# A change to a kernel

A Trainium2 kernel in Tile. Each change is traced through the code before it is run; then its result is given, and at the end why.

## The inputs

From the reference program:

~~~python
D_MODEL = 1024
BATCH = 1
SEQ = 512
DEPTH = 1
N_MIXERS = 2
D_FF = 4 * D_MODEL
EPS = 1e-6
GLA_HEADS = 4
GLA_DK = D_MODEL // 2
GLA_DV = D_MODEL
GLA_HEAD_K = GLA_DK // GLA_HEADS
GLA_HEAD_V = GLA_DV // GLA_HEADS
GLA_GATE_RANK = 16
GLA_GATE_NORM = 16.0
GLA_CHUNK = 64
GLA_IN = 2 * GLA_DK + 2 * GLA_DV + GLA_GATE_RANK
FOX_HEADS = 16
FOX_HEAD_DIM = D_MODEL // FOX_HEADS
FOX_BLOCK = 128
FOX_IN = 3 * D_MODEL + FOX_HEADS + D_MODEL
GDN_HEAD_K = 128
GDN_HEAD_V = 128
GDN_HEADS = D_MODEL // GDN_HEAD_V
GDN_CONV = 4
GDN_CHUNK = 64
GDN_QK_DIM = GDN_HEADS * GDN_HEAD_K
GDN_V_DIM = GDN_HEADS * GDN_HEAD_V
GDN_CONV_DIM = 2 * GDN_QK_DIM + GDN_V_DIM
ATT_HEAD_DIM = 128
ATT_HEADS = D_MODEL // ATT_HEAD_DIM
ATT_KV_HEADS = 2
ATT_Q_DIM = ATT_HEADS * ATT_HEAD_DIM
ATT_KV_DIM = ATT_KV_HEADS * ATT_HEAD_DIM
IDX_HEADS = 8
IDX_DIM = 64
TOPK_MAX = 256
Q_BLOCK = 128
ROPE_THETA = 500000.0
ROPE_FRACTION = 4
D_FF_2 = 4 * D_MODEL
_drawn_inputs = setup_inputs
def setup_inputs(seed=0):
    out = dict(first_inputs(seed))
    for name, value in second_inputs(seed + 1).items():
        if name != "x":
            out[name + "_2"] = value
    return out
def setup_inputs(seed=0):
    import zlib
    import numpy as np
    out = dict(_drawn_inputs(seed))
    spreads = {}
    factors = {'norm_mix_g_2': 3.689,
     'gdn_norm_g_2': 7.784,
     'q_norm_g_2': 8.0,
     'k_norm_g_2': 8.0,
     'norm_mlp_g_2': 11.252}
    for name, (base, spread) in spreads.items():
        noise = np.random.default_rng([zlib.crc32(name.encode()), seed]).standard_normal(out[name].shape)
        drawn = base * np.exp(spread * noise) if base else spread * noise
        out[name] = __import__('jax').numpy.asarray(drawn.astype(out[name].dtype))
    for name, factor in factors.items():
        out[name] = (out[name] * factor).astype(out[name].dtype)
    return out
~~~

## The kernel

This version passes the check below. Parts that the changes do not touch are left out, as marked.

~~~python
import numpy as np
from contextlib import ExitStack
import concourse.bass as bass
import concourse.tile as tile
from concourse import mybir
F32 = mybir.dt.float32
F32R = mybir.dt.float32r
BF16 = mybir.dt.bfloat16
U8 = mybir.dt.uint8
I32 = mybir.dt.int32
AF = mybir.ActivationFunctionType
OP = mybir.AluOpType
AX = mybir.AxisListType
PSUM = bass.MemoryType.PSUM
DRAM = bass.MemoryType.DRAM
S, D, F = 512, 1024, 4096
NT = S // 128
EPS = 1e-6
def wview(w, r0, nk, c0, nc_):
    return w[r0:r0 + nk * 128, c0:c0 + nc_].rearrange("(k p) c -> p k c", p=128)
class Ctx:
    def __init__(self, tc, stack, consts):
# ... lines 23 to 25 left out
        self.const = self.enter(tc.tile_pool(name="const", bufs=1))
        self.xp = self.enter(tc.tile_pool(name="xp", bufs=1))
        self.hp = self.enter(tc.tile_pool(name="hp", bufs=1))
        self.wp = self.enter(tc.tile_pool(name="wp", bufs=2))
        self.st = self.enter(tc.tile_pool(name="st", bufs=4))
        self.wk = self.enter(tc.tile_pool(name="wk", bufs=2))
        self.sm = self.enter(tc.tile_pool(name="sm", bufs=4))
        self.ps = self.enter(tc.tile_pool(name="ps", bufs=1, space=PSUM))
        self.dram = self.enter(tc.tile_pool(name="dr", bufs=1, space=DRAM))
        self.hT = (self.hp.tile([128, 8, S], F32R, name="hH"), self.hp.tile([128, 8, S], F32R, name="hL"))
        self.eps = {}
        for f in (1, 4):
            self.eps[f] = self.const.tile([128, 1], F32, name="eps%d" % f)
            nc.vector.memset(self.eps[f], f * EPS)
        nc.scalar.activation(self.const.tile([128, 1], F32, name="warm"), self.eps[1], AF.Sqrt)
        self.c, self.consts = {}, consts
    def load_consts(self, names):
        nc = self.nc
        for name in names:
            ap = self.consts[name]
            if name == "gmask":
                f = self.t2("gm")[:, 0:448]
                nc.gpsimd.dma_start(f, ap.rearrange("p l i -> p (l i)"))
                t = self.const.tile([128, 7, 64], U8, name="c_gmask")
                nc.gpsimd.tensor_copy(t.rearrange("p l i -> p (l i)"), f)
            else:
                t = self.const.tile(list(ap.shape), ap.dtype, name="c_" + name)
                nc.gpsimd.dma_start(t, ap)
            self.c[name] = t
    def psum(self, tag="pp", shape=(128, 512)):
        bufs = {"pp": 2, "pt": 2, "pa": 1, "pi": 1, "pr": 2}[tag]
        return self.ps.tile(list(shape), F32, name=tag, tag=tag, bufs=bufs)
    def gain(self, ap, n, eng=None):
        g = self.st.tile([128, n], F32, name="gain", tag="ws")
        (eng or self.nc.gpsimd).dma_start(g, bass.AP(tensor=ap.tensor, offset=ap.offset, ap=[[0, 128], [1, n]]))
        return g
    def split(self, H, L, src, eng=None):
        self.nc.scalar.activation(H, src, AF.Copy)
        if eng is None:
            self.nc.vector.tensor_sub(L, src, H.bitcast(F32))
        else:
            for k in range(src.shape[1]):
                eng.tensor_sub(L[:, k, :], src[:, k, :], H[:, k, :].bitcast(F32))
    def piece(self, w, r0, c0, n=512, eng=None):
        nc = self.nc
        H = self.wp.tile([128, 8, n], F32R, name="wH", tag="wH")
        L = self.wp.tile([128, 8, n], F32R, name="wL", tag="wL")
        for h in range(4):
            s = self.st.tile([128, 2, n], F32, name="ws", tag="ws")
            nc.sync.dma_start(s, wview(w, r0 + 256 * h, 2, c0, n))
            self.split(H[:, 2 * h:2 * h + 2, :], L[:, 2 * h:2 * h + 2, :], s, eng)
        return H, L
    def mm3(self, out, aH, aL, bH, bL, start, stop):
        m = self.nc.tensor.matmul
        m(out, aH, bH, start=start, stop=False)
        m(out, aL, bH, start=False, stop=False)
        m(out, aH, bL, start=False, stop=stop)
    def nat(self, a, W, t, ks=range(8)):
        (aH, aL), (H, L) = a, W
        p = self.psum("pp")
        for k in ks:
            ts = slice(t * 128, t * 128 + 128)
            self.mm3(p, aH[:, k, ts], aL[:, k, ts], H[:, k, :], L[:, k, :], k == ks[0], k == ks[-1])
        return p
    def nat_steps(self, a, W, t):
        (aH, aL), (H, L) = a, W
        p = self.psum("pp")
        ts = slice(t * 128, t * 128 + 128)
        for k in range(8):
            self.mm3(p, aH[:, k, ts], aL[:, k, ts], H[:, k, :], L[:, k, :], k == 0, k == 7)
            yield p
    def tr(self, a, W, m, p=None, ts=slice(0, S)):
        (aH, aL), (H, L) = a, W
        if p is None:
            p = self.psum("pp")
        for k in range(8):
            ms = slice(m * 128, m * 128 + 128)
            self.mm3(p[:, ts], H[:, k, ms], L[:, k, ms], aH[:, k, ts], aL[:, k, ts], k == 0, k == 7)
        return p
    def rstd(self, ss, n, w=1, f=1, ins=False):
        r = self.sm.tile([128, w], F32, name="rs", tag="rs%d" % w)
        i = self.nc.scalar.activation(r, ss, AF.Sqrt, scale=float(f) / n, bias=self.eps[f])
        self.nc.vector.reciprocal(r, r)
        return (r, i.ins) if ins else r
    def rsqrt(self, x, y, t):
        v = self.nc.vector
        v.tensor_scalar(t.bitcast(I32), x.bitcast(I32), 1, None, op0=OP.logical_shift_right)
        v.tensor_scalar(y.bitcast(I32), t.bitcast(I32), -1.0, 1597463007.0, op0=OP.mult, op1=OP.add)
        for _ in range(3):
            v.tensor_mul(t, y, y)
            v.scalar_tensor_tensor(t, t, -0.5, x, op0=OP.mult, op1=OP.mult)
            v.scalar_tensor_tensor(y, t, 1.5, y, op0=OP.add, op1=OP.mult)
    def sumsq(self, src, n, ss=None):
        if ss is None:
            ss = self.sm.tile([128, 1], F32, name="ss", tag="ss")
            j = self.wk.tile([128, 1024], BF16, name="junk", tag="t2", bufs=5)
        else:
            j = self.wk.tile([128, 256], BF16, name="junk2", bufs=1)
        self.nc.scalar.activation(j[:, :n], src, AF.Square, accum_out=ss)
        return ss
    def t2(self, name):
        return self.wk.tile([128, 512], F32, name=name, tag="t2", bufs=5)
    def xtile(self, t):
        return self.xp.tile([128, D], F32, name="x%d" % t, tag="x%d" % t)
    def to_T(self, src, t, b):
        nc, dst = self.nc, self.hT
        p = self.psum("pt")
        for j in range(4):
            nc.tensor.transpose(p[:, j * 128:j * 128 + 128], src[:, j * 128:j * 128 + 128], self.c["ident"])
        ks, ts = slice(4 * b, 4 * b + 4), slice(t * 128, t * 128 + 128)
        pv = p.rearrange("p (j t) -> p j t", j=4)
        self.split(dst[0][:, ks, ts], dst[1][:, ks, ts], pv)
    def norm_T(self, x, gain, t):
        r = self.rstd(self.sumsq(x, D), D)
        xn = []
        for j in (slice(0, 512), slice(512, 1024)):
            xn.append(self.t2("xn"))
            self.nc.vector.scalar_tensor_tensor(xn[-1], x[:, j], r, gain[:, j], op0=OP.mult, op1=OP.mult)
        for b in range(2):
            self.to_T(xn[b], t, b)
def gla(C, x_in, P, done):
    tc, nc = C.tc, C.nc
    hT = C.hT
# ... lines 149 to 151 left out
    with tc.tile_pool(name="gla", bufs=1) as G:
        w_in = P["l0_w_in"]
        def w2k(name, tag):
            return G.tile([128, 4, 128], F32, name=name, tag=tag, bufs={"X": 4, "c2": 14}[tag])
# ... lines 156 to 164 left out
        wup = G.tile([16, 512], F32, name="wup")
        nc.gpsimd.dma_start(wup, P["l0_w_gk_up"])
        bgk = C.const.tile([128, 4], F32, name="bgk")
        nc.gpsimd.dma_start(bgk, P["l0_b_gk"].rearrange("(h p) -> p h", p=128))
        gon = G.tile([128, 256], F32, name="gon")
        ap = P["l0_g_onorm"]
        nc.gpsimd.dma_start(gon, bass.AP(tensor=ap.tensor, offset=ap.offset, ap=[[0, 128], [1, 256]]))
        C.load_consts([n for n in C.consts if n != "ident"])
        gs = C.st.tile([128, 8, 128], F32, name="ws", tag="ws")
        nc.sync.dma_start(gs, wview(w_in, 0, 8, 2960, 128))
        gH = C.wp.tile([128, 8, 128], F32R, name="wH", tag="wH")
        gL = C.wp.tile([128, 8, 128], F32R, name="wL", tag="wL")
# ... lines 177 to 180 left out
        glow = G.tile([16, S], F32, name="glow")
# ... lines 182 to 210 left out
        rg = G.tile([128, NT, D], F32, name="rg")
        def gate(p, j, t):
            r = rg[:, t, j * 512:j * 512 + 512]
            nc.scalar.activation(r, p, AF.Tanh, scale=0.5)
            nc.vector.scalar_tensor_tensor(r, r, 1.0, p, op0=OP.add, op1=OP.mult)
            r2 = r.rearrange("p (h v) -> p h v", h=2)
            nc.gpsimd.tensor_mul(r2, r2, gon[:, None, :].to_broadcast([128, 2, 256]))
        def steps():
            for t in range(NT):
                for p in C.nat_steps(hT, Wv, t):
                    yield
                nc.scalar.activation(v[t][:, 512:1024], p, AF.Copy)
            for j in range(2):
                W = C.piece(w_in, 0, 2048 + 512 * j, eng=nc.gpsimd)
                for t in range(NT):
                    for p in C.nat_steps(hT, W, t):
                        yield
                    gate(p, j, t)
        fill = steps()
        filled = [0]
        def filler(n):
            for _ in range(n):
                filled[0] += 1
                next(fill, None)
        acc = [w2k("acc", "c2") for h in range(4)]
        qe, kn = [], []
        eb = G.tile([128, 4, 4], F32, name="eb")
        def halves(x, l):
            return x.rearrange("p c (n o s) -> p c n o s", o=2, s=1 << l)
        def exponents(h, l):
            s = 1 << l
            bl = halves(b[h], l)
            ref = bl[:, :, :, 0, s - 1:s].to_broadcast([128, 4, 64 // s, s])
            X = w2k("X", "X")
            Xl = halves(X, l)
            nc.vector.tensor_sub(Xl[:, :, :, 0, :], ref, bl[:, :, :, 0, :])
            nc.vector.tensor_sub(Xl[:, :, :, 1, :], bl[:, :, :, 1, :], ref)
            nc.scalar.activation(X, X, AF.Exp, scale=1.0 / 16.0)
            return X
        def factors(X, h, l):
            Xl = halves(X, l)
            for o, src in ((0, k), (1, q)):
                nc.vector.tensor_mul(Xl[:, :, :, o, :], Xl[:, :, :, o, :], halves(src[h], l)[:, :, :, o, :])
# ... lines 254 to 266 left out
        def place(p, h, l):
            n, s = 64 >> l, 1 << l
            if l > 4:
                for i in range(n):
                    ks = slice(2 * s * i, 2 * s * i + s)
                    nc.scalar.activation(halves(acc[h], l)[ks, :, i, 1, :],
                                         p.rearrange("p (c n s) -> p c n s", c=4, s=s)[ks, :, i, :], AF.Copy)
                return
            m = C.c["gmask"][:, l, :].rearrange("p (n s) -> p n s", s=s)
            nc.vector.copy_predicated(halves(acc[h], l)[:, :, :, 1, :],
                                      m[:, None].to_broadcast([128, 4, 64 // s, s]),
                                      p.rearrange("p (c n s) -> p c n s", c=4, s=s))
        def diagonal(h):
            p = C.psum("pa")
            for c in range(NT):
                nc.tensor.matmul(p[:, c * 128:c * 128 + 128], k[h][:, c, :], q[h][:, c, :], start=True, stop=True)
            nc.vector.tensor_mul(acc[h], p.rearrange("p (c i) -> p c i", c=4),
                                 C.c["ident"][:, None, :].to_broadcast([128, 4, 128]))
# ... lines 285 to 319 left out
        Wo = [C.piece(P["l0_w_out"], 0, 0), C.piece(P["l0_w_out"], 0, 512)]
        st = G.tile([128, 4, 256], F32, name="state")
        x1 = []
        def recur(c):
            ss = C.sm.tile([128, 4], F32, name="ss4", tag="ss4")
# ... lines 325 to 371 left out
def mlp(C, x, w1, w2, done):
    tc, nc = C.tc, C.nc
    hT = C.hT
    with tc.tile_pool(name="mlp", bufs=14) as M:
        def up(qn):
            u = []
            for j in range(2):
                W = C.piece(w1, 0, qn * 1024 + j * 512)
# ... lines 380 to 384 left out
                for m in range(4):
# ... lines 386 to 388 left out
                    H = M.tile([128, 512], F32R, name="uH")
                    L = M.tile([128, 512], F32R, name="uL")
# ... lines 391 to 396 left out
        def down(qn, u):
            for j in range(2):
                H, L = C.piece(w2, qn * 1024, j * 512)
                for t in range(NT):
                    p = C.psum("pp")
                    ts = slice(t * 128, t * 128 + 128)
                    for k in range(8):
                        C.mm3(p, u[k][0][:, ts], u[k][1][:, ts], H[:, k, :], L[:, k, :], k == 0, k == 7)
                    xs = x[t][:, j * 512:j * 512 + 512]
                    nc.vector.tensor_add(xs, p, xs)
                    if qn == 3:
                        done(t, j)
# ... lines 409 to 413 left out
FILL = -3.4028235e38
NEG = -3.0e38
class Hybrid:
    def __init__(self, C, P, H):
        self.C, self.P, self.H = C, P, H
# ... lines 419 to 421 left out
        def bc(name, ap, n, pool=H):
            t = pool.tile([128, n], F32, name=name)
            nc.gpsimd.dma_start(t, bass.AP(tensor=ap.tensor, offset=ap.offset, ap=[[0, 128], [1, n]]))
            return t
        self.bc = bc
        self.gg = bc("gg", P["gdn_norm_g_2"], 128)
        self.al = H.tile([128, 2], F32, name="al")
# ... lines 429 to 434 left out
        self.cw = H.tile([128, 4, 24], F32, name="cw")
        nc.vector.tensor_scalar(self.cw.rearrange("p j b -> p (j b)"), p[:, 0:96], 0.5, None, op0=OP.mult)
        self.m = [None] * NT
    def h512(self, t, w):
        return t.rearrange("p (h d) -> p h d", d=w)
    def small(self):
        C, nc, H = self.C, self.nc, self.H
        s1 = C.st.tile([128, 8, 128], F32, name="ws", tag="ws")
        nc.sync.dma_start(s1, wview(self.w, 0, 8, 6160, 128))
        s2 = C.st.tile([128, 8, 16], F32, name="ws", tag="ws")
        nc.sync.dma_start(s2, wview(self.w, 0, 8, 4096, 16))
        gH, gL = (self.A.tile([128, 8, 128], F32R, name="gw", tag="sm", bufs=2) for _ in range(2))
# ... lines 447 to 450 left out
        self.T = self.A.tile([128, S], F32, name="T")
# ... lines 452 to 455 left out
        self.sN = self.A.tile([128, NT, 128], F32, name="sN")
        nc.vector.tensor_copy(self.sN.rearrange("p t c -> p (t c)"), p)
        self.iw = H.tile([128, NT, 8], F32, name="iw")
        nc.vector.tensor_scalar(self.iw, self.sN[:, :, 104:112], 8.0 ** -0.5 * 64.0 ** -0.5, None, op0=OP.mult)
    def decays(self):
        C, nc, H = self.C, self.nc, self.H
        T = p = self.T
# ... lines 463 to 477 left out
        self.gcd = C.dram.tile([8, 512], F32, name="gcd")
        nc.gpsimd.dma_start(self.gcd[:, :], T[g8, :])
        gl = H.tile([128, 4], F32, name="gl")
        nc.vector.tensor_copy(gl[g8, :], T[g8, :].rearrange("p (c t) -> p c t", c=4)[:, :, 127])
        gld = C.dram.tile([1, 32], F32, name="gld")
        nc.gpsimd.dma_start(gld.rearrange("o (h c) -> (o h) c", h=8), gl[g8, :])
        glb = H.tile([128, 8, 4], F32, name="glb")
# ... lines 485 to 489 left out
        self.gc = H.tile([128, NT, 8], F32, name="gc")
        nc.vector.tensor_copy(self.gc, pv[:, :, 64:72])
        self.beta = H.tile([128, NT, 8], F32, name="beta")
        nc.vector.tensor_scalar(self.beta, pv[:, :, 96:104], 0.5, 0.5, op0=OP.mult, op1=OP.add)
        self.egc = H.tile([128, NT, 8], F32, name="egc")
        nc.scalar.activation(self.egc, self.gc, AF.Exp)
        nc.vector.tensor_scalar(self.egc, self.egc, -1.0, None, op0=OP.mult)
        self.edl = H.tile([128, NT, 8], F32, name="edl")
        nc.vector.tensor_sub(self.edl, glb.rearrange("p h c -> p c h"), self.gc)
        nc.scalar.activation(self.edl, self.edl, AF.Exp)
        self.egl = H.tile([128, 8, 4], F32, name="egl")
        nc.scalar.activation(self.egl, glb, AF.Exp)
    def rope(self, x, cos, sin, half, eng):
        nh = x.shape[1]
        a = self.A.tile([128, 8, 2, half], F32, name="ra%d" % half, tag="ra", bufs=1)[:, 0:nh]
        b = self.A.tile([128, 8, 2, half], F32, name="rb%d" % half, tag="rb", bufs=1)[:, 0:nh]
        x2 = x[:, :, 0:2 * half].rearrange("p h (o d) -> p h o d", o=2)
        eng.tensor_mul(a, x2, cos[:, None, None, :].to_broadcast([128, nh, 2, half]))
        for o in range(2):
            eng.tensor_mul(b[:, :, o, :], x2[:, :, 1 - o, :], sin[:, o:o + 1, :].to_broadcast([128, nh, half]))
        eng.tensor_add(x2, a, b)
    def rope_i(self, x, t):
        self.rope(x, self.C.c["cosi"][:, t, :], self.C.c["sini"][:, t, :, :], 8, self.nc.vector)
    def rope_a(self, x, t):
        self.rope(x, self.C.c["cosa"][:, t, :], self.C.c["sina"][:, t, :, :], 16, self.nc.vector)
    def index_q(self, W, t):
        C, nc = self.C, self.nc
        if t == 1:
            self.iqT = self.A.tile([128, 4, S], F32, name="iqT", tag="q8", bufs=2)
        x = self.A.tile([128, 512], F32, name="nq", bufs=2)
        nc.scalar.activation(x, C.nat(C.hT, W, t), AF.Copy)
        self.rope_i(self.h512(x, 64), t)
        p = C.psum("pt")
        for j in range(4):
            nc.tensor.transpose(p[:, j * 128:j * 128 + 128], x[:, j * 128:j * 128 + 128], C.c["ident"])
        nc.scalar.activation(self.iqT[:, :, t * 128:t * 128 + 128], p.rearrange("p (j t) -> p j t", j=4), AF.Copy)
    def index_k(self):
        C, nc = self.C, self.nc
        self.ikT = self.A.tile([128, S], F32, name="ikT")
        p = C.psum("pt")
        for t in range(NT):
            x = self.A.tile([128, 2, 64], F32, name="ik", bufs=2)
            nc.vector.tensor_copy(x[:, 0, :], self.sN[:, t, 0:64])
            self.rope_i(x[:, 0:1, :], t)
            nc.vector.tensor_copy(x[:, 1, :], x[:, 0, :])
            nc.tensor.transpose(p[:, t * 128:t * 128 + 128], x.rearrange("p a d -> p (a d)"), C.c["ident"])
        nc.scalar.activation(self.ikT, p, AF.Copy)
    def score(self, t):
        C, nc = self.C, self.nc
        n = t * 128 + 128
        w = self.A.tile([128, S], F32, name="score", bufs=3)[:, 0:n]
        for h in range(8):
# ... lines 542 to 545 left out
            r = self.A.tile([128, S], F32, name="ir", bufs=2)[:, 0:n]
# ... lines 547 to 554 left out
    def select(self, t, w):
        C, nc = self.C, self.nc
        n = t * 128 + 128
        for _ in range(16):
            m8 = C.sm.tile([128, 8], F32, name="m8", tag="m8")
            nc.vector.max(m8, w)
            nc.vector.match_replace(w, m8, w, FILL)
            yield
        mb = self.A.tile([128, S], BF16, name="mb", tag="mb%d" % t)[:, 0:n]
        nc.vector.tensor_scalar(mb, w, FILL, -1.0e30, op0=OP.not_equal, op1=OP.mult)
        self.mb[t] = mb
    def headnorm(self, p, nh, gain, t, out, c0):
        C, nc = self.C, self.nc
        n = nh * 128
        pv = self.h512(p[:, 0:n], 128)
        x = self.A.tile([128, 512], F32, name="nq", bufs=2)
        xv = self.h512(x[:, 0:n], 128)
        ss = C.sm.tile([128, 4], F32, name="ss4", tag="ss4")
# ... lines 573 to 583 left out
    def att_kv(self, W, t):
        C, nc = self.C, self.nc
        if t == 0:
            self.KT = self.A.tile([128, 2, S], F32, name="KT")
            self.V = self.A.tile([128, NT, 256], F32, name="V")
        p = C.nat(C.hT, W, t)
        nc.scalar.activation(self.V[:, t, :], p[:, 256:512], AF.Copy)
        self.headnorm(p, 2, self.kg, t, self.KT, 0)
    def att_q(self, W, kv, t):
        C = self.C
        if t == 0:
            self.QT[kv] = self.A.tile([128, 4, S], F32, name="QT", tag="q8", bufs=2)
        self.headnorm(C.nat(C.hT, W, t), 4, self.qg, t, self.QT[kv], 0)
    def attend(self, t, kv):
        C, nc = self.C, self.nc
        n = t * 128 + 128
        sc = 128.0 ** -0.5
        sums = C.sm.tile([128, 4], F32, name="sums", tag="sums")
        po = C.psum("pi")
        for j in range(4):
            p = C.psum("pr")
            nc.tensor.matmul(p[:, 0:n], self.QT[kv][:, j, t * 128:t * 128 + 128], self.KT[:, kv, 0:n], start=True, stop=True)
            se = self.A.tile([128, 2, S], F32, name="sm", tag="sm", bufs=2)
            s, e = se[:, 0, 0:n], se[:, 1, 0:n]
            mx = C.sm.tile([128, 1], F32, name="mx", tag="mx")
# ... lines 609 to 617 left out
        r = C.sm.tile([128, 4], F32, name="rsum", tag="rsum")
# ... lines 619 to 625 left out
    def gate_first(self, W, t):
        C = self.C
        self.m[t] = C.xtile(t)
        self.nc.scalar.activation(self.m[t][:, 0:512], C.nat(C.hT, W, t), AF.Copy, scale=0.5)
    def gate_second(self, W, t):
        C, nc = self.C, self.nc
        g = self.A.tile([128, 512], F32, name="nq", bufs=2)
        nc.scalar.activation(g, C.nat(C.hT, W, t), AF.Tanh, scale=0.5)
        ms = self.m[t][:, 512:1024]
        nc.vector.scalar_tensor_tensor(ms, g, 1.0, ms, op0=OP.add, op1=OP.mult)
    def conv(self, p, blk, out):
        nc = self.nc
        w = self.cw
        u = self.C.t2("u")
        nc.scalar.activation(u, p, AF.Copy)
        nc.scalar.activation(out, p, AF.Copy, scale=w[:, 3, blk:blk + 1])
        for d in (1, 2, 3):
            nc.vector.scalar_tensor_tensor(out[:, d:], u[:, 0:S - d], w[:, 3 - d, blk:blk + 1], out[:, d:],
                                           op0=OP.mult, op1=OP.add)
        nc.scalar.activation(u, out, AF.Tanh)
        nc.vector.scalar_tensor_tensor(out, u, 1.0, out, op0=OP.add, op1=OP.mult)
    def to_nat(self, xT, tag="pt"):
        p = self.C.psum(tag)
        for c in range(NT):
            cs = slice(c * 128, c * 128 + 128)
            self.nc.tensor.transpose(p[:, cs], xT[:, cs], self.C.c["ident"])
        return p
    def sq4(self, p, ss):
        for c in range(NT):
            self.C.sumsq(p[:, c * 128:c * 128 + 128], 128, ss[:, c:c + 1])
    def g2(self, name, bufs):
        return self.B.tile([128, S], F32, name=name, tag=name, bufs=bufs)
    def bcol(self, c):
        return c[:, :, None].to_broadcast([128, NT, 128])
    def gdn_decay(self, h):
        C, nc = self.C, self.nc
        gcb = C.t2("gcb")
        nc.sync.dma_start(gcb, self.gcd[h:h + 1, :].to_broadcast([128, S]))
        Dm = self.g2("qk", 4)
        for t in range(NT):
            cs = slice(t * 128, t * 128 + 128)
            nc.vector.scalar_tensor_tensor(Dm[:, cs], gcb[:, cs], self.gc[:, t, h:h + 1], C.c["dmask"],
                                           op0=OP.subtract, op1=OP.min)
        nc.scalar.activation(Dm, Dm, AF.Exp)
        qd = self.g2("qd", 4)
        nc.scalar.activation(qd, gcb, AF.Exp)
        return dict(qk=Dm, qd=qd, h=h)
    def gdn_k(self, p, hd):
        C, nc = self.C, self.nc
        h = hd["h"]
        kT = hd["kT"] = self.g2("kT", 4)
        self.conv(p, 8 + h, kT)
        pA = C.psum("pa")
        for t in range(NT):
            cs = slice(t * 128, t * 128 + 128)
            nc.tensor.matmul(pA[:, cs], kT[:, cs], kT[:, cs], start=True, stop=True)
        pn = self.to_nat(kT)
        c = hd["c"] = self.B.tile([128, 2, 4], F32, name="cc", bufs=5)
        self.sq4(pn, c[:, 0])
        nc.vector.tensor_scalar(c[:, 0], c[:, 0], EPS, None, op0=OP.add)
        nc.vector.reciprocal(c[:, 1], c[:, 0])
        nc.vector.tensor_mul(c[:, 1], c[:, 1], self.beta[:, :, h])
        AT = hd["AT"] = self.AT[h // 2 % 2][:, 512 * (h % 2):512 * (h % 2) + 512]
        for t in range(NT):
            cs = slice(t * 128, t * 128 + 128)
            nc.vector.scalar_tensor_tensor(AT[:, cs], pA[:, cs], c[:, 1, t:t + 1], hd["qk"][:, cs],
                                           op0=OP.mult, op1=OP.mult)
        kd = hd["kd"] = self.g2("kd", 4)
        for t in range(NT):
            cs = slice(t * 128, t * 128 + 128)
            nc.scalar.activation(kd[:, cs], pn[:, cs], AF.Copy, scale=self.edl[:, t, h:h + 1])
    def gdn_q(self, p, hd):
        C, nc = self.C, self.nc
        qT = C.t2("qT")
        self.conv(p, hd["h"], qT)
        pQ = C.psum("pa")
        for t in range(NT):
            cs = slice(t * 128, t * 128 + 128)
            nc.tensor.matmul(pQ[:, cs], hd["kT"][:, cs], qT[:, cs], start=True, stop=True)
        nc.vector.tensor_mul(hd["qk"], pQ, hd["qk"])
        nc.gpsimd.tensor_mul(hd["qd"], qT, hd["qd"])
        self.sq4(self.to_nat(qT), self.ssq[:, hd["h"]])
    def gdn_v(self, p, hd):
        C, nc = self.C, self.nc
        vT = C.t2("vT")
        self.conv(p, 16 + hd["h"], vT)
        y = C.sm.tile([128, 4], F32, name="ny", tag="ny")
        x = hd["c"][:, 0]
        C.rsqrt(x, y, C.sm.tile([128, 4], F32, name="nt", tag="nt"))
        nc.vector.tensor_mul(y, y, x)
        bv = hd["bv"] = self.g2("bv", 4)
        nc.vector.tensor_mul(self.h512(bv, 128), self.h512(self.to_nat(vT), 128), self.bcol(y))
    def substitute(self, pair):
        C, nc, B = self.C, self.nc, self.B
        eng = nc.vector
        da = C.dram.tile([32, 32, 32], F32, name="da", tag="da", bufs=2)
        AT = self.AT[pair[0]["h"] // 2 % 2].rearrange("p (c t) -> p c t", c=8)
        for b in range(4):
            bs = slice(32 * b, 32 * b + 32)
            nc.sync.dma_start(da[8 * b:8 * b + 8].rearrange("c j i -> j c i"), AT[bs, :, bs])
        blk = self.blk[pair[0]["h"] // 2 % len(self.blk)]
        nc.sync.dma_start(blk.rearrange("p j i -> p (j i)"),
                          da.rearrange("b j i -> b (j i)")[None].to_broadcast([4, 32, 1024]))
        T, tmp, Uo = self.T3
        eng.tensor_copy(T, C.c["eye8"])
        for j in range(31):
            n = 31 - j
            eng.tensor_mul(tmp[:, 0:n], blk[:, j, j + 1:, None].to_broadcast([128, n, 8]),
                           T[:, j:j + 1, :].to_broadcast([128, n, 8]))
            eng.tensor_sub(T[:, j + 1:], T[:, j + 1:], tmp[:, 0:n])
        eng.tensor_copy(Uo, T.rearrange("p i c -> p c i"))
        du = C.dram.tile([32, 4, 8, 32], F32, name="du", tag="du", bufs=2)
        nc.sync.dma_start(du.rearrange("b o k i -> o b (k i)"), Uo.rearrange("p k i -> p (k i)"))
        U = self.U[pair[0]["h"] // 2 % len(self.U)]
        for b in range(4):
            bs = slice(32 * b, 32 * b + 32)
            nc.sync.dma_start(U[bs, :, bs], du[8 * b:8 * b + 8].rearrange("c o k i -> (o k) c i"))
        for i, hd in enumerate(pair):
            hd["U"] = U[:, 4 * i:4 * i + 4, :]
    def invert(self, hd):
        C, nc, B = self.C, self.nc, self.B
        AT = self.h512(hd["AT"], 128)
        U = hd["U"]
        pi = ("pi", "pa")[hd["h"] % 2]
        p = C.psum(pi)
        for c in range(4):
            nc.tensor.transpose(p[:, c * 128:c * 128 + 128], U[:, c, :], C.c["ident"])
        Tm = B.tile([128, S], F32, name="Tm", bufs=2)
# ... lines 754 to 756 left out
        a = [slice(32 * b, 32 * b + 32) for b in range(4)]
        p = C.psum(pi)
        pv = p[:, 0:128].rearrange("p (c k) -> p c k", c=4)
        for c in range(4):
            m(pv[a[1], c], AT[a[0], c, a[1]], Tm[a[0], c, a[0]], start=True, stop=True)
            m(pv[a[3], c], AT[a[2], c, a[3]], Tm[a[2], c, a[2]], start=True, stop=True)
        Q = self.Q[hd["h"] % 2]
# ... lines 764 to 779 left out
        Q = self.Q[hd["h"] % 2]
# ... lines 781 to 786 left out
    def recur(self, hd, c):
        C, nc, B = self.C, self.nc, self.B
        h = hd["h"]
        if c == 0:
            hd["st"] = B.tile([128, 128], F32, name="st", bufs=3)
            hd["o"] = self.g2("o", 2)
        st = hd["st"]
        cs = slice(c * 128, c * 128 + 128)
        p = C.psum("pr")
        if c:
            nc.tensor.matmul(p[:, 0:128], hd["kT"][:, cs], st, start=True, stop=True)
            y = B.tile([128, 128], F32, name="y", bufs=2)
            nc.vector.scalar_tensor_tensor(y, p[:, 0:128], self.egc[:, c, h:h + 1], hd["bv"][:, cs],
                                           op0=OP.mult, op1=OP.add)
        else:
            y = hd["bv"][:, cs]
        nc.tensor.matmul(p[:, 128:256], hd["U"][:, c, :], y, start=True, stop=True)
        v2 = B.tile([128, 128], F32, name="v2", bufs=2)
        nc.scalar.activation(v2, p[:, 128:256], AF.Copy, scale=hd["c"][:, 1, c:c + 1])
        if c < NT - 1:
            nc.tensor.matmul(p[:, 384:512], hd["kd"][:, cs], v2, start=True, stop=True)
        po = p[:, 256:384]
        nc.tensor.matmul(po, hd["qk"][:, cs], v2, start=True, stop=(c == 0))
        if c:
            nc.tensor.matmul(po, hd["qd"][:, cs], st, start=False, stop=True)
        if c == 0:
            nc.vector.tensor_copy(st, p[:, 384:512])
# ... lines 814 to 816 left out
        C.sumsq(po, 128, self.sso[:, h, c:c + 1])
        nc.vector.tensor_copy(hd["o"][:, cs], po)
    def zgate(self, W, j, t):
        C, nc = self.C, self.nc
        js = slice(512 * j, 512 * j + 512)
        p = C.nat(C.hT, W, t)
        Z = C.t2("Z")
        nc.scalar.activation(Z, p, AF.Tanh, scale=0.5)
        nc.vector.scalar_tensor_tensor(Z, Z, 1.0, p, op0=OP.add, op1=OP.mult)
        zv = self.h512(Z, 128)
        nc.gpsimd.tensor_mul(zv, zv, self.gg[:, None, :].to_broadcast([128, 4, 128]))
        nc.sync.dma_start(self.zd[t][:, js], Z)
    def agate(self, W, j, t):
        C, nc = self.C, self.nc
        js = slice(512 * j, 512 * j + 512)
        Z = C.t2("Zl")
        nc.sync.dma_start(Z, self.zd[t][:, js])
        g = C.t2("ga")
        nc.scalar.activation(g, C.nat(C.hT, W, t), AF.Tanh, scale=0.5)
        nc.vector.scalar_tensor_tensor(Z, g, 1.0, Z, op0=OP.add, op1=OP.mult)
        return Z
    def outnorm(self, j):
        C, nc = self.C, self.nc
        hs = slice(4 * j, 4 * j + 4)
        f = self.B.tile([128, 3, 4, NT], F32, name="f", bufs=2)
        x, y = f[:, 0], f[:, 1]
        nc.vector.tensor_scalar(x, self.ssq[:, hs], EPS, 128.0 * 128.0 * EPS, op0=OP.add, op1=OP.mult)
        nc.vector.tensor_add(x, x, self.sso[:, hs])
        nc.vector.tensor_scalar(x, x, 16.0 / 128.0, None, op0=OP.mult)
        C.rsqrt(x, y, f[:, 2])
        return y
    def merge(self, j, t, y, Z, last):
        C, nc = self.C, self.nc
        js = slice(512 * j, 512 * j + 512)
        a = C.t2("am")
        nc.sync.dma_start(a, self.ad[t][:, js])
        o = C.t2("om")
        n = 512 - 128 * len(last)
        nc.sync.dma_start(o[:, 0:n], self.od[t][:, 512 * j:512 * j + n])
        for h in range(4):
            hs = slice(h * 128, h * 128 + 128)
            src = o[:, hs] if h * 128 < n else last[h - n // 128]["o"][:, t * 128:t * 128 + 128]
            nc.vector.scalar_tensor_tensor(o[:, hs], src, y[:, h, t:t + 1], Z[:, hs], op0=OP.mult, op1=OP.mult)
        nc.vector.tensor_add(o, o, a)
        C.to_T(o, t, j)
    def piece2(self, c0, c1):
        C, nc = self.C, self.nc
        H = C.wp.tile([128, 8, 512], F32R, name="wH", tag="wH")
        L = C.wp.tile([128, 8, 512], F32R, name="wL", tag="wL")
        for j, c in ((0, c0), (1, c1)):
            for h in range(2):
                s = C.st.tile([128, 4, 256], F32, name="ws", tag="ws")
                nc.sync.dma_start(s, wview(self.w, 512 * h, 4, c, 256))
                d = (slice(None), slice(4 * h, 4 * h + 4), slice(256 * j, 256 * j + 256))
                C.split(H[d], L[d], s, nc.gpsimd)
        return H, L
    def gdn(self):
        C, nc, hT, w = self.C, self.nc, self.C.hT, self.w
        x = [C.xtile(t) for t in range(NT)]
        self.AT = x[1:3]
        self.blk = [x[3].rearrange("p (j i) -> p j i", j=32)]
        self.T3 = [x[0][:, 256 * i:256 * i + 256].rearrange("p (a b) -> p a b", b=b) for i, b in enumerate((8, 8, 32))]
        self.Q = [x[0][:, 768:1024].rearrange("p (a b) -> p a b", b=64), self.B.tile([128, 4, 64], F32, name="Q")]
        self.od = C.dram.tile([NT, 128, D], F32, name="od")
        self.ssq = self.H.tile([128, 8, 4], F32, name="ssq")
        self.sso = self.H.tile([128, 8, 4], F32, name="sso")
        self.zd = C.dram.tile([NT, 128, D], F32, name="zd")
        self.U = [self.B.tile([128, 2 * NT, 128], F32, name="U%d" % i) for i in range(2)]
# ... lines 885 to 889 left out
        def proj(s):
            i = order.index(s)
            if i % 2 == 0:
                Wq[i // 2] = self.piece2(*[cols[n[0]] + 256 * int(n[1]) for n in order[i:i + 2]])
            return (C.tr(hT, Wq[i // 2], 2 * (i % 2) + j) for j in range(2))
        hd = {}
        def pair(g):
            return hd[2 * g], hd[2 * g + 1]
        def R(g):
            for x in pair(g):
                self.invert(x)
            for c in range(NT):
                for x in pair(g):
                    self.recur(x, c)
            if g < 3:
                for x in pair(g):
                    h = x["h"]
                    nc.sync.dma_start(self.od[:, :, h * 128:h * 128 + 128].rearrange("c p d -> p c d"),
                                      self.h512(x["o"], 128))
        def K(g):
            for h in (2 * g, 2 * g + 1):
                hd[h] = self.gdn_decay(h)
            for p, x in zip(proj("k%d" % g), pair(g)):
                self.gdn_k(p, x)
            self.substitute(pair(g))
        def Q(g):
            for p, x in zip(proj("q%d" % g), pair(g)):
                self.gdn_q(p, x)
        def V(g):
            for p, x in zip(proj("v%d" % g), pair(g)):
                self.gdn_v(p, x)
        def gates(c):
            return C.piece(w, 0, c, eng=nc.gpsimd)
        def Z(j, *ts):
            for t in ts:
                self.zgate(Wz[j], j, t)
        def G(*ts):
            for t in ts:
                nc.sync.dma_start(self.zd[t][:, 0:512], self.agate(W, 0, t))
        Wz = {}
        K(0)
        Wz[0] = gates(3072)
        Z(0, 0, 1)
        K(1)
        Z(0, 2, 3)
        Q(0)
        V(0)
        R(0)
        K(2)
        Wz[1] = gates(3584)
        Z(1, 0, 1)
        Q(1)
        Z(1, 2, 3)
        V(1)
        R(1)
        K(3)
        Q(2)
        W = gates(6232)
        G(0, 1)
        V(2)
        R(2)
        G(2, 3)
        Q(3)
        V(3)
        with self.tc.high_priority():
            R(3)
        W = gates(6744)
        Wo = [C.piece(self.P["w_out_2"][0], 0, 512 * j) for j in range(2)]
        y = [self.outnorm(j) for j in range(2)]
        out = []
        for t in range(NT):
            out.append(C.xtile(t))
            nc.gpsimd.dma_start(out[t], self.xd[t])
            self.merge(1, t, y[1], self.agate(W, 1, t), pair(3))
            z = C.t2("Zm")
            nc.sync.dma_start(z, self.zd[t][:, 0:512])
            self.merge(0, t, y[0], z, [])
        for j in range(2):
            for t in range(NT):
                xs = out[t][:, j * 512:j * 512 + 512]
                nc.vector.tensor_add(xs, C.nat(hT, Wo[j], t), xs)
                if j:
                    self.done(out[t], t)
        return out
    def run(self):
        C, nc, tc = self.C, self.nc, self.tc
        w, hT = self.w, C.hT
        with tc.tile_pool(name="att", bufs=1) as self.A:
            self.qg = self.bc("qg", self.P["q_norm_g_2"], 128, self.A)
            self.kg = self.bc("kg", self.P["k_norm_g_2"], 128, self.A)
            self.QT, self.mb = [None, None], [C.c["cmask"], None, None, None]
            W = C.piece(w, 0, 5648)
            Wk = C.piece(w, 0, 5136)
            for f, X, t in ((self.index_q, W, 1), (self.index_q, W, 2), (self.att_kv, Wk, 0), (self.att_kv, Wk, 1),
                            (self.index_q, W, 3), (self.att_kv, Wk, 2)):
                f(X, t)
            self.small()
            self.att_kv(Wk, 3)
            self.index_k()
            def columns(c):
                return C.piece(w, 0, c, eng=nc.gpsimd)
            sc = [None] + [self.score(t) for t in range(1, NT)]
            def rounds():
                for t in range(1, NT):
                    yield from self.select(t, sc[t])
            sel = rounds()
            def select(n):
                for _ in range(n):
                    next(sel, None)
            select(4)
            Wq, Wg = columns(4112), columns(7256)
            for q, t in ((1, 0), (1, 1), (0, 0), (1, 2), (0, 1), (1, 3), (0, 2), (0, 3)):
                if q:
                    self.att_q(Wq, 0, t)
                else:
                    self.gate_first(Wg, t)
                select(4)
            Wq, Wg = columns(4624), columns(7768)
            for t in range(NT):
                self.att_q(Wq, 1, t)
                select(4)
            with tc.issue_after(self.sqrt):
                for t in range(NT):
                    nc.scalar.activation(self.m[t][:, 0:512], self.m[t][:, 0:512], AF.Tanh)
                for kv in range(2):
                    for t in range(NT):
                        self.attend(t, kv)
                    if not kv:
                        self.decays()
                for t in range(NT):
                    self.gate_second(Wg, t)
            self.ad = C.dram.tile([NT, 128, D], F32, name="ad")
            for t in range(NT):
                nc.sync.dma_start(self.ad[t], self.m[t])
        with tc.tile_pool(name="gdn", bufs=1) as self.B:
            return self.gdn()
        return self.o
def hybrid(C, x, P, done):
    with C.tc.tile_pool(name="hy", bufs=1) as H:
        return hybrid_in(C, x, P, H, done)
def hybrid_in(C, x, P, H, done):
    nc = C.nc
    xd = C.dram.tile([NT, 128, D], F32, name="xd")
    for t in range(NT):
        nc.gpsimd.dma_start(xd[t], x[t])
    hy = Hybrid(C, P, H)
    hy.xd, hy.done = xd, done
    return hy.run()
def rope_consts(rot):
    half = rot // 2
    inv = (500000.0 ** (-np.arange(0, rot, 2, dtype=np.float32) / np.float32(rot)).astype(np.float64)).astype(np.float32)
    ang = np.arange(S, dtype=np.float32)[:, None] * inv[None, :]
    c, s = np.cos(ang), np.sin(ang)
    c = c.reshape(NT, 128, half).transpose(1, 0, 2)
    s = np.stack([-s, s], 1).reshape(NT, 128, 2, half).transpose(1, 0, 2, 3)
    return np.ascontiguousarray(c), np.ascontiguousarray(s)
def gla_masks():
    j = np.arange(128)[:, None]
    out = np.zeros((128, 7, 64), np.float32)
    for l in range(7):
        s = 1 << l
        n, r = np.divmod(np.arange(64), s)
        out[:, l, :] = (j // (2 * s) == n[None, :]) & (j % (2 * s) < s)
    return out
# ... lines 1054 to 1066 left out
def kernel_body(tc, out, consts, P):
    nc = tc.nc
    with ExitStack() as stack:
        C = Ctx(tc, stack, consts)
        def norm_for(gain):
            g = []
            def done(x, t):
                if not g:
                    g.append(C.gain(P[gain], D))
                C.norm_T(x, g[0], t)
            return done
        x = gla(C, P["x"], P, norm_for("l0_norm_ffn"))
        fin, mix = [], []
        def after_first(t, j):
            if j == 0:
                return
            if not fin:
                fin.append(C.gain(P["final_norm"], D))
                mix.append(C.gain(P["norm_mix_g_2"], D))
            xt = x[t]
            r = C.rstd(C.sumsq(xt, D), D)
            nc.vector.scalar_tensor_tensor(xt, xt, r, fin[0], op0=OP.mult, op1=OP.mult)
            C.norm_T(xt, mix[0], t)
# ... lines 1090 to 1092 left out
        def store(t, j):
            js = slice(j * 512, j * 512 + 512)
            nc.sync.dma_start(ov[:, t, js], x[t][:, js])
        mlp(C, x, P["w_mlp_up_2"][0], P["w_mlp_down_2"][0], store)
_INS = ["x", "l0_norm_mix", "l0_w_in", "l0_w_gk_up", "l0_b_gk", "l0_g_onorm", "l0_w_out", "l0_norm_ffn",
        "l0_w_ff1", "l0_w_ff2", "final_norm", "norm_mix_g_2", "w_in_2", "conv_w_2", "a_log_2", "dt_bias_2",
        "gdn_norm_g_2", "q_norm_g_2", "k_norm_g_2", "w_out_2", "norm_mlp_g_2", "w_mlp_up_2", "w_mlp_down_2"]
def kernel(**inputs):
# ... lines 1101 to 1104 left out
    def dram(name, a):
        arrays[name] = a = np.ascontiguousarray(a)
        return nc.dram_tensor(name, a.shape, mybir.dt.from_np(a.dtype), kind="ExternalInput").ap()
    P = {n: dram(f"in_{n}_dram", inputs[n]) for n in _INS}
    consts = {n: dram(f"const_{n}", a) for n, a in host_consts().items()}
    out = nc.dram_tensor("out_0_dram", (1, S, D), F32, kind="ExternalOutput").ap()
# ... lines 1111 to 1115 left out
~~~

## The check

Each version is built for the chip and then run in the instruction-level simulator with its race detector on. The run must end, and the outputs must be finite and agree with the reference within bounds. A version can fail by a data race, a semaphore race, a deadlock, NaN or inf, wrong values, a read of memory that it has not written, or a refusal by the build. The simulator fills memory that was never written with NaN and refuses most reads of bytes that still belong to an earlier tile. Tile gives a tile its slot at its first write; tiles of one tag take their slots in the order in which the code first writes them, while other ready work may be reordered; a deadlock over slots is found when the kernel is built. The race detector takes semaphore waits and drains, with what follows from them, as order. Queue order serves between TensorE's matmuls and transposes, except in the row-tile case below; on another engine it does not order a compute instruction's write after an earlier compute instruction's read, whatever the distance. It also counts as data races, when nothing orders them, two engines on one PSUM bank and 32-partition quadrant, reads included; two matmuls from different row tiles of one tiling mode into one bank and quadrant; and two Pool instructions in which different Q7 cores both read or both write the same 16 partitions, the cores being counted from each operand's start partition. A wait on an engine's compute instruction covers its earlier compute instructions. Most reads of SBUF or PSUM bytes last written under another tensor's name are refused, padding included.

## Change 1, to the kernel above

~~~diff
--- before.py
+++ after.py
@@ -80,12 +80,13 @@
         m(out, aH, bH, start=start, stop=False)
         m(out, aL, bH, start=False, stop=False)
         m(out, aH, bL, start=False, stop=stop)
-    def nat(self, a, W, t, ks=range(8)):
+    def nat(self, a, W, t, ks=range(8), p=None):
         (aH, aL), (H, L) = a, W
-        p = self.psum("pp")
+        if p is None:
+            p = self.psum("pp")
         for k in ks:
             ts = slice(t * 128, t * 128 + 128)
-            self.mm3(p, aH[:, k, ts], aL[:, k, ts], H[:, k, :], L[:, k, :], k == ks[0], k == ks[-1])
+            self.mm3(p, aH[:, k, ts], aL[:, k, ts], H[:, k, :], L[:, k, :], k == 0, k == 7)
         return p
     def nat_steps(self, a, W, t):
         (aH, aL), (H, L) = a, W
@@ -688,8 +689,9 @@
         AT = hd["AT"] = self.AT[h // 2 % 2][:, 512 * (h % 2):512 * (h % 2) + 512]
         for t in range(NT):
             cs = slice(t * 128, t * 128 + 128)
-            nc.vector.scalar_tensor_tensor(AT[:, cs], pA[:, cs], c[:, 1, t:t + 1], hd["qk"][:, cs],
-                                           op0=OP.mult, op1=OP.mult)
+            i = nc.vector.scalar_tensor_tensor(AT[:, cs], pA[:, cs], c[:, 1, t:t + 1], hd["qk"][:, cs],
+                                               op0=OP.mult, op1=OP.mult)
+        hd["AT_ins"] = i.ins
         kd = hd["kd"] = self.g2("kd", 4)
         for t in range(NT):
             cs = slice(t * 128, t * 128 + 128)
@@ -702,7 +704,7 @@
         for t in range(NT):
             cs = slice(t * 128, t * 128 + 128)
             nc.tensor.matmul(pQ[:, cs], hd["kT"][:, cs], qT[:, cs], start=True, stop=True)
-        nc.vector.tensor_mul(hd["qk"], pQ, hd["qk"])
+        hd["qk_ins"] = nc.vector.tensor_mul(hd["qk"], pQ, hd["qk"]).ins
         nc.gpsimd.tensor_mul(hd["qd"], qT, hd["qd"])
         self.sq4(self.to_nat(qT), self.ssq[:, hd["h"]])
     def gdn_v(self, p, hd):
@@ -715,17 +717,19 @@
         nc.vector.tensor_mul(y, y, x)
         bv = hd["bv"] = self.g2("bv", 4)
         nc.vector.tensor_mul(self.h512(bv, 128), self.h512(self.to_nat(vT), 128), self.bcol(y))
-    def substitute(self, pair):
-        C, nc, B = self.C, self.nc, self.B
-        eng = nc.vector
-        da = C.dram.tile([32, 32, 32], F32, name="da", tag="da", bufs=2)
+    def blocks_out(self, pair):
+        C, nc = self.C, self.nc
+        da = pair[0]["da"] = C.dram.tile([32, 32, 32], F32, name="da", tag="da", bufs=2)
         AT = self.AT[pair[0]["h"] // 2 % 2].rearrange("p (c t) -> p c t", c=8)
         for b in range(4):
             bs = slice(32 * b, 32 * b + 32)
             nc.sync.dma_start(da[8 * b:8 * b + 8].rearrange("c j i -> j c i"), AT[bs, :, bs])
-        blk = self.blk[pair[0]["h"] // 2 % len(self.blk)]
-        nc.sync.dma_start(blk.rearrange("p j i -> p (j i)"),
-                          da.rearrange("b j i -> b (j i)")[None].to_broadcast([4, 32, 1024]))
+    def blocks_in(self, pair):
+        self.nc.sync.dma_start(self.blk.rearrange("p j i -> p (j i)"),
+                               pair[0]["da"].rearrange("b j i -> b (j i)")[None].to_broadcast([4, 32, 1024]))
+    def substitute(self, pair):
+        C, nc, blk = self.C, self.nc, self.blk
+        eng = nc.vector
         T, tmp, Uo = self.T3
         eng.tensor_copy(T, C.c["eye8"])
         for j in range(31):
@@ -845,7 +849,7 @@
         nc.vector.tensor_scalar(x, x, 16.0 / 128.0, None, op0=OP.mult)
         C.rsqrt(x, y, f[:, 2])
         return y
-    def merge(self, j, t, y, Z, last):
+    def merge(self, j, t, y, Z, last=()):
         C, nc = self.C, self.nc
         js = slice(512 * j, 512 * j + 512)
         a = C.t2("am")
@@ -858,7 +862,7 @@
             src = o[:, hs] if h * 128 < n else last[h - n // 128]["o"][:, t * 128:t * 128 + 128]
             nc.vector.scalar_tensor_tensor(o[:, hs], src, y[:, h, t:t + 1], Z[:, hs], op0=OP.mult, op1=OP.mult)
         nc.vector.tensor_add(o, o, a)
-        C.to_T(o, t, j)
+        return o
     def piece2(self, c0, c1):
         C, nc = self.C, self.nc
         H = C.wp.tile([128, 8, 512], F32R, name="wH", tag="wH")
@@ -874,7 +878,7 @@
         C, nc, hT, w = self.C, self.nc, self.C.hT, self.w
         x = [C.xtile(t) for t in range(NT)]
         self.AT = x[1:3]
-        self.blk = [x[3].rearrange("p (j i) -> p j i", j=32)]
+        self.blk = x[3].rearrange("p (j i) -> p j i", j=32)
         self.T3 = [x[0][:, 256 * i:256 * i + 256].rearrange("p (a b) -> p a b", b=b) for i, b in enumerate((8, 8, 32))]
         self.Q = [x[0][:, 768:1024].rearrange("p (a b) -> p a b", b=64), self.B.tile([128, 4, 64], F32, name="Q")]
         self.od = C.dram.tile([NT, 128, D], F32, name="od")
@@ -911,7 +915,10 @@
                 hd[h] = self.gdn_decay(h)
             for p, x in zip(proj("k%d" % g), pair(g)):
                 self.gdn_k(p, x)
-            self.substitute(pair(g))
+            self.blocks_out(pair(g))
+        def solve(g, after):
+            with self.tc.issue_after(after):
+                self.substitute(pair(g))
         def Q(g):
             for p, x in zip(proj("q%d" % g), pair(g)):
                 self.gdn_q(p, x)
@@ -925,51 +932,69 @@
                 self.zgate(Wz[j], j, t)
         def G(*ts):
             for t in ts:
-                nc.sync.dma_start(self.zd[t][:, 0:512], self.agate(W, 0, t))
+                nc.sync.dma_start(self.zd[t][:, 0:512], self.merge(0, t, y0, self.agate(W, 0, t)))
         Wz = {}
         K(0)
+        self.blocks_in(pair(0))
         Wz[0] = gates(3072)
         Z(0, 0, 1)
         K(1)
+        solve(0, hd[3]["AT_ins"])
         Z(0, 2, 3)
         Q(0)
+        self.blocks_in(pair(1))
         V(0)
         R(0)
         K(2)
+        solve(1, hd[4]["AT_ins"])
         Wz[1] = gates(3584)
         Z(1, 0, 1)
         Q(1)
         Z(1, 2, 3)
+        self.blocks_in(pair(2))
         V(1)
         R(1)
+        y0 = self.outnorm(0)
         K(3)
+        solve(2, hd[7]["AT_ins"])
         Q(2)
         W = gates(6232)
-        G(0, 1)
+        G(0)
         V(2)
+        self.blocks_in(pair(3))
+        G(1)
         R(2)
-        G(2, 3)
         Q(3)
+        solve(3, hd[6]["qk_ins"])
         V(3)
         with self.tc.high_priority():
             R(3)
+        G(2, 3)
         W = gates(6744)
-        Wo = [C.piece(self.P["w_out_2"][0], 0, 512 * j) for j in range(2)]
-        y = [self.outnorm(j) for j in range(2)]
+        Wo = C.piece(self.P["w_out_2"][0], 0, 0)
+        Zs = []
+        for t in range(NT):
+            Zs.append(self.agate(W, 1, t))
+            om = C.t2("om")
+            nc.sync.dma_start(om, self.zd[t][:, 0:512])
+            C.to_T(om, t, 0)
+        y1 = self.outnorm(1)
+        ps = [C.psum(n) for n in ("pp", "pp", "pa", "pi")]
+        for t in range(NT):
+            C.nat(hT, Wo, t, range(4), ps[t])
         out = []
         for t in range(NT):
             out.append(C.xtile(t))
             nc.gpsimd.dma_start(out[t], self.xd[t])
-            self.merge(1, t, y[1], self.agate(W, 1, t), pair(3))
-            z = C.t2("Zm")
-            nc.sync.dma_start(z, self.zd[t][:, 0:512])
-            self.merge(0, t, y[0], z, [])
-        for j in range(2):
-            for t in range(NT):
-                xs = out[t][:, j * 512:j * 512 + 512]
-                nc.vector.tensor_add(xs, C.nat(hT, Wo[j], t), xs)
-                if j:
-                    self.done(out[t], t)
+            C.to_T(self.merge(1, t, y1, Zs[t], pair(3)), t, 1)
+        for t in range(NT):
+            C.nat(hT, Wo, t, range(4, 8), ps[t])
+            nc.vector.tensor_add(out[t][:, 0:512], ps[t], out[t][:, 0:512])
+        Wo = C.piece(self.P["w_out_2"][0], 0, 512)
+        for t in range(NT):
+            xs = out[t][:, 512:1024]
+            nc.vector.tensor_add(xs, C.nat(hT, Wo, t), xs)
+            self.done(out[t], t)
         return out
     def run(self):
         C, nc, tc = self.C, self.nc, self.tc
~~~

### Trace

**Step 1. Hunks in order.**
- `nat` gains `p=None`. Its start and stop become `k == 0` and `k == 7`.
- `gdn_k` and `gdn_q` record `AT_ins` and `qk_ins`.
- `substitute` is cut into `blocks_out` (AT to DRAM tile `da`, bufs=2), `blocks_in` (`da` to `blk`, which is x[3]) and the solve on T3, which is x[0].
- `merge` gets `last=()` and returns `o` (tag `t2`) instead of calling `to_T`.
- `self.blk` becomes one view instead of a one-element list.
- `K` ends in `blocks_out`. `solve` wraps `substitute` in `issue_after`.
- `G` now merges half 0 and stores the result in `zd[t][:, 0:512]`. `G(2, 3)` moves after `R(3)`.
- The tail holds four gates `Zs` (tag `t2`), four PSUM tiles `ps` (pp, pp, pa, pi), and output weight pieces loaded one at a time.

**Step 2. `nat` flags.** With the default `ks=range(8)`, `ks[0]` is 0 and `ks[-1]` is 7, so every old caller is unchanged. With `range(4)`, k=0 starts and nothing stops. With `range(4, 8)`, nothing starts and k=7 stops. The Trainium skill (PSUM) says a matmul without the first flag adds where the written bit is set. Between the halves `ps[t]` holds its own bank, and `to_T` uses tag `pt`, another bank. The sum over eight k is whole, so the flags are right.

**Step 3. PSUM tags in the tail.** "pp" has bufs 2, "pa" 1 and "pi" 1. The `ps` list takes all of the pp slots. Does anything ask for a pp tile before `ps` is released? `agate` calls `nat` in the first tail loop, ahead of the writes to `ps`. Between the two halves only `to_T` allocates PSUM, from `pt`. The next pp request is `C.nat(hT, Wo, t)` in the last loop, after each `tensor_add(out[t][:, 0:512], ps[t], ...)`. That closes it.

**Step 4. `da`, `blk` and AT.** Are the block buffers overwritten before they are read?
- Pair 0: `K(0)` writes da0, `blocks_in(pair(0))` reads it into `blk`, and `solve(0)` reads `blk` after `K(1)`.
- Pair 1: da1 is written in `K(1)`. `blocks_in(pair(1))` is traced after `solve(0)`, so writing `blk` is a tracked write after read.
- Pair 2: `blocks_in(pair(2))` follows `solve(1)`.
- Pair 3: `blocks_in(pair(3))` follows `solve(2)`, and `solve(3)` follows it.
- `self.AT[h // 2 % 2]`: `K(2)` rewrites AT[0] after `R(0)` has been traced, and `K(3)` rewrites AT[1] after `R(1)`.

`hd["U"]` is set by `solve(g)` ahead of `R(g)` for every g. Program order gives tracked dependencies here, so no hazard remains.

**Step 5. `issue_after` edges.** Could an edge point backwards? `hd[3]["AT_ins"]` is traced in `K(1)`, before `solve(0)`. `hd[4]` is in `K(2)`, before `solve(1)`. `hd[7]` is in `K(3)`, before `solve(2)`. `hd[6]["qk_ins"]` is in `Q(3)`, before `solve(3)`. None of these instructions depends on its solve: pair 1's AT needs `kT`, `c` and `qk`, not U of pair 0. There is no cycle from these edges.

**Step 6. `G` and the data of half 0.** `merge(0, ...)` with `last=()` gives n = 512, so it loads `od[t][:, 0:512]`, heads 0 to 3. `R(0)` and `R(1)` store these. `y0 = self.outnorm(0)` comes after `R(1)` and reads `ssq` and `sso` for heads 0 to 3, filled by then. The store rewrites the same `zd` columns that `agate` read first. In tag `t2` one G trip holds Zl, ga, am and om. `ga` ends at the `agate` product, so three tiles stay to the end, within five. This is sound.

**Step 7. Weight slots.** `W = gates(6232)` now lives across `Q(3)` and `V(3)`. Tag wH has two slots. The piece order is in lines left out, partly `gdn`. One slot remains for the projections, which suffices if they use one piece at a time. Nothing printed shows a fault.

**Step 8. Slots of `t2` in the tail, the first loop.** `t2` is `self.wk.tile([128, 512], F32, name=name, tag="t2", bufs=5)`: five slots for every name. `Zs.append(self.agate(W, 1, t))` keeps each Zl alive until `merge(1, t, ...)`.
- t=0: Zl0 and ga0 are written. ga0 is freed after the product. om is loaded, transposed by `to_T` and freed.
- t=1 and t=2: the same, with Zl1 and Zl2 added.
- t=3: Zl0 to Zl3 take four slots and ga3 the fifth. ga3 ends at `scalar_tensor_tensor(Z, g, 1.0, Z, ...)`, and om takes its slot, ending after `to_T`.

So the first loop ends with four slots held by Zl0 to Zl3 and one slot free.

**Step 9. The same tag in the second loop.** What does `merge(1, 0, y1, Zs[0], pair(3))` need?
- `a = C.t2("am")`, first written by `nc.sync.dma_start(a, self.ad[t][:, js])`. This takes the fifth slot. Its last reader is `nc.vector.tensor_add(o, o, a)`.
- `o = C.t2("om")`, first written by `nc.sync.dma_start(o[:, 0:n], ...)` with n = 512 - 256 = 256. This needs a sixth slot.

Who can release a slot? Zl0's last reader is the `scalar_tensor_tensor(o[:, hs], src, y..., Z[:, hs], ...)` of h=3, which writes `o`, so it waits for o's slot; for h=0 and 1 it also reads o. Zl1 to Zl3 are read only in later merges, whose own tiles come after this om in the tag. am waits for the `tensor_add` that reads o. All five holders wait on om, and om waits on one of them.

**Step 10. Can an order escape it?** If om were written before am, the products would free Zl0 and am could follow. But tiles of one tag are first written in code order, and `a`'s DMA stands before `o`'s. Other users of tag `t2` offer no extra slot. `junk` in `sumsq` appears only without `ss`, in `self.done`, later. Was the old tail within the count? It held one Z, am, om and then z, which is at most four beside a short-lived ga, so five sufficed. The new count is 4 + 1 + 1 = 6 against 5.

**Step 11. Remaining places.** `out.append(C.xtile(t))` reuses x slots after `R(3)`, whose readers are traced earlier. The second `Wo` piece reuses the wH slots after `W`. `Zs` is read at its own t. Nothing here comes sooner.

**Step 12. Forecast.** The flags, block buffers and edges hold. The slot cycle on `t2` among Zl0 to Zl3, am and om is certain on every schedule, because the first-write order within the tag is fixed. It is met while the kernel is built, before any value is computed. The expected result is a deadlock over slots at the first `merge(1, 0, ...)`.

Verdict before the run: it deadlocks (chance of passing: 4 in 100).

### Result

The version deadlocked.

~~~text
DeadlockException: Deadlock detected!
Tile om_9991 (needed by I-9992, InstDMACopy from kernel.py::859) is waiting for a slot of tag 't2' of pool 'wk' (bufs=5); all of that tag's slots are held by Zl_9764, Zl_9803, Zl_9842, Zl_9881, am_9989.
Tile wH_10336 (needed by I-10340, InstActivation from kernel.py::63) is waiting for a slot of tag 'wH' (without tag= or offset=, a tile's tag is its name) of pool 'wp' (bufs=2); all of that tag's slots are held by wH_10111, wH_9746.
Tile ws_10350 (needed by I-10351, InstDMACopy from kernel.py::75) is waiting for a slot of tag 'ws' (without tag= or offset=, a tile's tag is its name) of pool 'st' (bufs=4); all of that tag's slots are held by gain_10155, ws_10338, ws_10342, ws_10346.
Tile pp_10129 (needed by I-10130, InstMatmult from kernel.py::80) is waiting for a slot of tag 'pp' (without tag= or offset=, a tile's tag is its name) of pool 'ps' (bufs=2); all of that tag's slots are held by pp_9935, pp_9936.
If the tiles on a line above must be live at the same time, raise bufs= for their tag or give some of them another tag.
  line 1136, in kernel: with tile.TileContext(nc) as tc:
~~~

## Trying a fix

Steps 8 to 10 found this: om_9991 needs a sixth slot of 't2', while the four Zl tiles and am_9989 hold all five. The wH, ws and pp lines follow from that stall. The four long-lived gates need slots elsewhere; the four 'bv' slots fit.

~~~diff
--- before.py
+++ after.py
@@ -831,8 +831,9 @@
         nc.gpsimd.tensor_mul(zv, zv, self.gg[:, None, :].to_broadcast([128, 4, 128]))
         nc.sync.dma_start(self.zd[t][:, js], Z)
-    def agate(self, W, j, t):
+    def agate(self, W, j, t, Z=None):
         C, nc = self.C, self.nc
         js = slice(512 * j, 512 * j + 512)
-        Z = C.t2("Zl")
+        if Z is None:
+            Z = C.t2("Zl")
         nc.sync.dma_start(Z, self.zd[t][:, js])
         g = C.t2("ga")
@@ -975,5 +976,5 @@
         Zs = []
         for t in range(NT):
-            Zs.append(self.agate(W, 1, t))
+            Zs.append(self.agate(W, 1, t, self.g2("bv", 4)))
             om = C.t2("om")
             nc.sync.dma_start(om, self.zd[t][:, 0:512])
~~~

The merges then hold only am and om in t2. Tag bv already has four tiles of 128 by 512 fp32, last used in R(2) and R(3), and R(3) needs nothing from the tail, so no space is added and no cycle forms. Each reused tile is fully loaded from zd before a read. The remaining risk is a race or a wrong value behind the deadlock, in the split solve or the half sums; it looks small. Chance of passing: 85 in 100.

The patched version passed the check.

The run confirms that the gates fit in tag `bv` and that no further fault shows in the simulator; the patched version was not run on a chip. The patch cures the slot cycle and keeps every part of the change. Two of the four gates must now wait for the `bv` tiles last read in `R(3)`. The run does not test the other hunks alone.

## Why change 1 failed

Live tiles of one tag are counted against its `bufs`, whatever their names, and first writes keep code order. This rule comes from `tag="t2", bufs=5` in the code and from the check's text. Before the change, each gate went straight into its own `merge(1, t, ...)`, so no gate outlived its trip and the live tiles stayed within five.

On a chip. The build stops while the instructions are being ordered, so no program exists and nothing reaches a chip.

The trace in hindsight. Steps 8 to 10 decided it, and they hold.

Step 7 rested on left-out lines of `gdn`. The patched version keeps that order of pieces and passes, so the doubt closes. No second fault showed.

To carry over. When a loop is split so that its tiles outlive it, count all tiles live at once under the shared tag, whatever their names, against `bufs`, and include the ones the consumer writes before its first release.
